# A change to a kernel

A Trainium2 kernel in Tile. Each change is traced through the code before it is run; then its result is given, and at the end why.

## The inputs

From the reference program:

~~~python
D_MODEL = 2048
BATCH = 1
SEQ = 512
DEPTH = 2
MEM_TOKENS = 256
EPS = 1e-6
ROPE_THETA = 10000.0
Q_BLOCK = 128
MLA_HEADS = D_MODEL // 256
QK_NOPE_DIM = 128
QK_ROPE_DIM = 64
QK_HEAD_DIM = QK_NOPE_DIM + QK_ROPE_DIM
V_HEAD_DIM = 128
Q_LORA_RANK = D_MODEL // 4
KV_LORA_RANK = D_MODEL // 8
MLA_WIDTH = MLA_HEADS * V_HEAD_DIM
CONV_WIDTH = D_MODEL // 4
CONV_K = 3
MEM_HEADS = 4
MEM_HEAD_DIM = D_MODEL // 16
MEM_WIDTH = MEM_HEADS * MEM_HEAD_DIM
MIX_WIDTH = MLA_WIDTH + CONV_WIDTH + MEM_WIDTH
IN_SPLITS = (Q_LORA_RANK, KV_LORA_RANK, QK_ROPE_DIM, CONV_WIDTH, CONV_WIDTH, CONV_WIDTH, MEM_WIDTH, MIX_WIDTH)
IN_COLS = Q_LORA_RANK + KV_LORA_RANK + QK_ROPE_DIM + 3 * CONV_WIDTH + MEM_WIDTH + MIX_WIDTH
kernel_name = "hybrid_mla_shortconv_memory_encoder"
_drawn_inputs = setup_inputs
def setup_inputs(seed: int = 0) -> dict:
    key = jax.random.key(seed)
    ks = jax.random.split(key, 16)
    f32 = jnp.float32
    def w(k, shape, fan_in):
        return jax.random.normal(k, shape, f32) * (fan_in ** -0.5)
    def gain(k, shape):
        return 1.0 + 0.02 * jax.random.normal(k, shape, f32)
    x = jax.random.normal(ks[0], (BATCH, SEQ, D_MODEL), f32)
    mem = jax.random.normal(ks[1], (BATCH, MEM_TOKENS, D_MODEL), f32)
    offset = jax.random.randint(ks[2], (BATCH, 1), 0, 4096, dtype=jnp.int32)
    positions = (offset + jnp.arange(SEQ, dtype=jnp.int32)[None, :]).astype(jnp.int32)
    return {
        "x": x,
        "mem": mem,
        "positions": positions,
        "pre_norm_g": gain(ks[3], (DEPTH, D_MODEL)),
        "w_in": w(ks[4], (DEPTH, D_MODEL, IN_COLS), D_MODEL),
        "q_norm_g": gain(ks[5], (DEPTH, Q_LORA_RANK)),
        "w_uq": w(ks[6], (DEPTH, Q_LORA_RANK, MLA_HEADS * QK_HEAD_DIM), Q_LORA_RANK),
        "kv_norm_g": gain(ks[7], (DEPTH, KV_LORA_RANK)),
        "w_ukv": w(ks[8], (DEPTH, KV_LORA_RANK, MLA_HEADS * (QK_NOPE_DIM + V_HEAD_DIM)), KV_LORA_RANK),
        "conv_w": w(ks[9], (DEPTH, CONV_K, CONV_WIDTH), CONV_K),
        "mem_norm_g": gain(ks[10], (DEPTH, D_MODEL)),
        "w_mk": w(ks[11], (DEPTH, D_MODEL, MEM_WIDTH), D_MODEL),
        "w_mv": w(ks[12], (DEPTH, D_MODEL, MEM_WIDTH), D_MODEL),
        "w_o": w(ks[13], (DEPTH, MIX_WIDTH, D_MODEL), MIX_WIDTH),
        "post_norm_g": gain(ks[14], (DEPTH, D_MODEL)),
    }
def setup_inputs(seed=0):
    import zlib
    import numpy as np
    out = dict(_drawn_inputs(seed))
    spreads = {}
    factors = {'q_norm_g': 8.0, 'kv_norm_g': 8.0, 'mem_norm_g': 8.0}
    for name, (base, spread) in spreads.items():
        noise = np.random.default_rng([zlib.crc32(name.encode()), seed]).standard_normal(out[name].shape)
        drawn = base * np.exp(spread * noise) if base else spread * noise
        out[name] = __import__('jax').numpy.asarray(drawn.astype(out[name].dtype))
    for name, factor in factors.items():
        out[name] = (out[name] * factor).astype(out[name].dtype)
    return out
~~~

## The kernel

This version passes the check below. Parts that the changes do not touch are left out, as marked.

~~~python
import concourse.bass as bass
import concourse.tile as tile
from concourse import mybir
from concourse.masks import make_identity
F32 = mybir.dt.float32
F32R = mybir.dt.float32r
I32 = mybir.dt.int32
AF = mybir.ActivationFunctionType
ALU = mybir.AluOpType
AX = mybir.AxisListType
P = 128
D = 2048
S = 512
KT = D // P
NT = S // P
MT = 256
HEADS = 8
NOPE = 128
ROPE = 64
HALF = ROPE // 2
# ... lines 21 to 23 left out
O_Q, O_KV, O_PE = 0, 512, 768
# ... lines 25 to 39 left out
    for _ in range(n):
# ... lines 41 to 51 left out
RAW, PIECES, SLABS = 8, 4, 19
class Unit:
    def __init__(self, key, loads=(), more=None, plus=None, alloc=None, gain=None, keep=None, other=None):
        self.key = key
        self.loads = loads
        self.more = more
        self.plus = plus
        self.alloc = alloc
        self.gain = gain
        self.keep = keep
        self.other = other
        self.behind = None
class Program:
    def __init__(self, nc, raw, hi, lo, ahead=2, loads_ahead=6, more_ahead=5):
# ... lines 66 to 73 left out
        def f():
            self.early = n
            self.load(n)
# ... lines 77 to 79 left out
    def add(self, fn, units=(), room=0.0, ahead=None):
        self.steps.append((list(units), fn, room, self.ahead if ahead is None else ahead))
# ... lines 82 to 92 left out
    def run(self):
        nc = self.nc
        raw, hip, lop = self.pools
# ... lines 96 to 101 left out
        after = {a: b for cs in users.values() for a, b in zip(cs, cs[1:])}
# ... lines 103 to 117 left out
                    t = raw.tile([P, 1024], F32, tag="raw", name=f"wr{len(tiles)}")
# ... lines 119 to 123 left out
                    t = raw.tile([P, 1024], F32, tag="raw", name=f"wr{len(tiles)}")
# ... lines 125 to 148 left out
        def prep(upto):
            while at["prep"] < min(upto, len(seq)):
# ... lines 151 to 165 left out
                if u.alloc is None:
                    hi = hip.tile([P, 1024], F32R, tag="wh", name=f"wh{c}")
                    lo = lop.tile([P, 1024], F32R, tag="wl", name=f"wl{c}")
                else:
                    hi, lo = u.alloc()
# ... lines 171 to 191 left out
        for units, fn, room, ahead in self.steps:
            n = len(units)
            if n:
                load(c + n + self.ahead + self.loads_ahead)
                prep(c + n + ahead)
                keep = [e for e in late[-1:] if e[0] is not None and at["prep"] > c + n]
# ... lines 198 to 208 left out
def encoder(tc, x, mem, positions, pre_norm_g, w_in, q_norm_g, w_uq, kv_norm_g, w_ukv, conv_w,
# ... lines 210 to 218 left out
    raw_p = pool("raw", bufs=RAW, reuse_waits="tile")
    hi_p = pool("hi", bufs=3, reuse_waits="tile")
    lo_p = pool("lo", bufs=3, reuse_waits="tile")
# ... lines 222 to 224 left out
    dram = pool("dram", space=bass.MemoryType.DRAM)
    pr = Program(nc, raw_p, hi_p, lo_p)
    add = pr.add
    G = {}
    n_id = [0]
    def nm(s):
        n_id[0] += 1
        return f"{s}_{n_id[0]}"
    def bank(name="ps", dt=F32):
        return banks.tile([P, 512], dt, tag="bank", name=nm(name))
    def slab(name, dt=F32):
        return slabs.tile([P, D], dt, tag="slab", name=nm(name))
    def scrap(name, w=512, dt=F32):
        return piece.tile([P, 512], dt, tag="piece", name=nm(name))[:, :w]
    def small(w=1, tag="st"):
        return stat.tile([P, w], F32, tag=tag, name=nm(tag))
    def mm3s(items, late=1):
        for turn in ((0, 0), (0, 1) if late == 0 else (1, 0), (1, 0) if late == 0 else (0, 1)):
            for ps, a, b, first, last, kw in items:
                nc.tensor.matmul(ps, a[turn[0]], b[turn[1]], start=first and turn == (0, 0),
                                 stop=last and turn == ((1, 0) if late == 0 else (0, 1)), **kw)
    def split_to(hi, lo, src):
        nc.scalar.copy(hi, src)
        nc.vector.tensor_tensor(lo, src, hi.bitcast(F32), op=ALU.subtract)
    def rsqrt_mean(ssq, n, w=1):
        ms = small(w, "ms")
# ... lines 251 to 256 left out
    def setup():
        ident = scrap("ident", P)
        make_identity(nc, ident)
        identr = const.tile([P, P], F32R, name="identr")
# ... lines 261 to 263 left out
        G.update(ident=identr.bitcast(F32), identr=identr, mhalf=mhalf, junk=const.tile([P, 512], mybir.dt.bfloat16, name="junk"))
# ... lines 265 to 278 left out
        ps = bank("cps")
        nc.tensor.transpose(ps[:, :m], rows, G["ident"][:m, :m])
# ... lines 281 to 310 left out
            def g():
                a2, f, tot = (v["scr"][:, i, :] for i in (1, 3, 4))
                a = v["a1"].bitcast(F32) if hi else a2
                nc.vector.tensor_scalar_mul(v["ti"], a, part)
                nc.vector.scalar_tensor_tensor(f, a, part, v["ti"], op0=ALU.mult, op1=ALU.subtract)
                nc.vector.tensor_tensor(tot, tot, f, op=ALU.add)
# ... lines 317 to 347 left out
    class Left:
# ... lines 349 to 351 left out
        def split(self, name, p, src):
            t = self.ops[name, p] = slab(f"{name}{p}", F32R)
            c = src.shape[-1]
            hi, lo = (t[:, o:o + 1024].rearrange("p (k c) -> p k c", c=c) for o in (0, 1024))
# ... lines 356 to 367 left out
            def f():
                pr.flush()
                fn(*args, **kw)
# ... lines 371 to 386 left out
    def group(left, key, w, block, slot, passes, final, hold=None, by_two=False):
# ... lines 388 to 451 left out
        def products(q, c, tt, ops):
            hi, lo = (a.rearrange("p (j c) -> p j c", j=2) for a in ops)
            pr.until(lambda: left.there(LEFT[q], 2 * c, tt))
            pr.meet((LEFT[q], tt if left.by_tokens else c // 2))
            chained = q == "P4" or q == "P6" and not apart
            return [(bk[q][tt][:, :w], left.stationary(LEFT[q], 2 * c + j, tt), (hi[:, j, :], lo[:, j, :]),
                     c == 0 and j == 0 and not chained, c == 3 and j == 1, {"skip_group_check": True} if chained else {})
                    for j in range(2)]
        def step(q, c):
            def f(*ops):
                if c == 0:
                    banks_for(q)
                if c < 3:
                    mm3s([p for tt in range(2) for p in products(q, c, tt, ops[0])])
                    return
                for tt in range(2):
                    mm3s(products(q, c, tt, ops[0]))
                    pr.flush()
                    ended(q, tt)
            return f
        def two(q, c):
            def f(*ops):
                banks_for(q)
                for tt in range(2):
                    mm3s([p for d in range(2) for p in products(q, c + d, tt, ops[d])])
# ... lines 477 to 479 left out
            def f(*ops):
                if ops:
                    kept[c] = ops[0]
                if tt == 0 and c == 0:
                    pr.flush()
                    banks_for(q)
                mm3s(products(q, c, tt, kept[c]))
                if c == 3:
                    pr.flush()
                    ended(q, tt)
# ... lines 490 to 500 left out
        for k, names in enumerate(passes):
# ... lines 502 to 511 left out
            if by_two and k == 0:
                steps[:2] = [(two(names[0], 0), [unit(names[0], c) for c in range(2)], 0.0, 1)]
            out.append(steps)
        return out
    def row_factor(xt, junk):
        ssq = small()
        nc.scalar.activation(junk, xt, AF.Square, accum_out=ssq)
        return rsqrt_mean(ssq, D)
    def normalise_rows(xt, dst, on=None):
        r = row_factor(xt, dst)
        if on is nc.scalar:
            nc.scalar.activation(dst, xt, AF.Copy, scale=r)
        else:
            nc.vector.tensor_scalar_mul(dst, xt, r)
    def transpose_rows(l, t, src, quarters=range(4), on=None):
        if quarters[0] == 0:
            G[f"hT{t}"] = slab("hT").rearrange("p (k c) -> p k c", c=P)
        hT = G[f"hT{t}"]
        g = G[f"g1_{l}"].rearrange("p (k o) -> p k o", o=1)
        for q in quarters:
            ps = bank("hps")
            for j in range(4):
                nc.tensor.transpose(ps[:, j * P:(j + 1) * P], src[:, (4 * q + j) * P:(4 * q + j + 1) * P], G["ident"])
            if (on or (nc.vector if t < 2 else nc.scalar)) is nc.vector:
                nc.vector.tensor_tensor(hT[:, 4 * q:4 * q + 4, :], ps.rearrange("p (j c) -> p j c", j=4),
                                        g[:, 4 * q:4 * q + 4, :].broadcast_to([P, 4, P]), op=ALU.mult)
            else:
                for j in range(4):
                    nc.scalar.activation(hT[:, 4 * q + j, :], ps[:, j * P:(j + 1) * P], AF.Copy,
                                         scale=g[:, 4 * q + j, :])
# ... lines 542 to 545 left out
    def right_half(tt):
        a, b = G.pop(f"hT{tt}"), G.pop(f"hT{tt + 2}")
# ... lines 548 to 550 left out
    def first_load(t):
        xt = G[f"x{t}"] = slab("x")
        nc.sync.dma_start(xt, x[0, t * P:(t + 1) * P, :])
    def first_factor(t):
        G[f"hs{t}"] = slab("hs")
        G[f"r{t}"] = row_factor(G[f"x{t}"], G[f"hs{t}"])
    def first_rows(t, halves=(0, 1)):
        for h in halves:
            c = slice(h * 1024, (h + 1) * 1024)
            if t < 2:
                nc.vector.tensor_scalar_mul(G[f"hs{t}"][:, c], G[f"x{t}"][:, c], G[f"r{t}"])
            else:
                nc.scalar.activation(G[f"hs{t}"][:, c], G[f"x{t}"][:, c], AF.Copy, scale=G[f"r{t}"])
    def projection(l):
        def block(cols, w):
            def f(h, j, c):
                r = h * 1024 + c * 256
                return w_in[l, r:r + 256, cols[j]:cols[j] + w].rearrange("(a p) c -> p a c", p=P)
            return f
        C = {}
        def own(*names):
            def f():
                for n in names:
                    C[n] = slab(n).rearrange("p (t c) -> p t c", t=NT)
# ... lines 575 to 577 left out
        def fin_u(i, j, tt):
            t = 2 * i + tt
            key = "u", t
            C[key] = C.get(key, 0) + 1
            if C[key] == 2:
                nc.vector.tensor_tensor(C["gc"][:, t, :], C["gc"][:, t, :], C["xi"][:, t, :], op=ALU.mult)
        def fin_g(i, j, tt):
            t = 2 * i + tt
            key = "g", t
            C[key] = C.get(key, 0) + 1
            if j == 1:
                nc.scalar.activation(C["gg"][:, t, :], C["gg"][:, t, :], AF.Silu)
            if C[key] == 2:
                nc.vector.tensor_tensor(C["gb"][:, t, :], C["gb"][:, t, :], C["gg"][:, t, :], op=ALU.mult)
        def own_lat():
            two = [slab("lat") for _ in range(2)]
            C["lat"] = [two[t // 2][:, (t % 2) * 1024:(t % 2) * 1024 + 832] for t in range(NT)]
# ... lines 595 to 607 left out
    def mem_load():
        for t in range(2):
            G[f"mraw{t}"] = slab("mraw")
            nc.sync.dma_start(G[f"mraw{t}"], mem[0, t * P:(t + 1) * P, :])
    def mem_rows():
        for t in range(2):
            hs = slab("mhs")
            normalise_rows(G.pop(f"mraw{t}"), hs)
            G[f"mhs{t}"] = hs
    def mem_turn(q):
        if q % 4 == 0:
            G.setdefault("mT", []).append((slab("mH", F32R), slab("mL", F32R)))
        ps = bank("mps")
        for j in range(2):
            for t in range(2):
                kt = 2 * q + j
                nc.tensor.transpose(ps[:, (2 * j + t) * P:(2 * j + t + 1) * P],
                                    G[f"mhs{t}"][:, kt * P:(kt + 1) * P], G["ident"])
        sl = slice((q % 4) * 512, (q % 4 + 1) * 512)
        split_to(G["mT"][-1][0][:, sl], G["mT"][-1][1][:, sl], ps)
# ... lines 628 to 630 left out
    def mem_reload(i):
        t = slab(("mH", "mL")[i % 2], F32R)
# ... lines 633 to 635 left out
        else:
            G.setdefault("mT", []).append((G.pop("mT half"), t))
    def mem_kt(kt, sl=slice(None)):
        return tuple(t.rearrange("p (k c) -> p k c", c=256)[:, kt % 8, sl] for t in G["mT"][kt // 8])
    def mem_steps(l):
        def unit(name, w, kp):
            return Unit((name, l, kp), [w[kp * 256:(kp + 1) * 256, :].rearrange("(a p) c -> p a c", p=P)],
                        gain=lambda: [G[f"gm_{l}"][:, 2 * kp + a:2 * kp + a + 1] for a in range(2)])
        def keys(kp):
            def f(wk):
                if kp == 0:
                    two = [bank("mk") for _ in range(2)]
                    G["mk"] = [two[i // 2][:, (i % 2) * MT:(i % 2 + 1) * MT] for i in range(4)]
                    G["mv"] = [bank("mv") for _ in range(2)]
                kh, kl = (a.rearrange("p (j c) -> p j c", j=2) for a in wk)
                mm3s([(G["mk"][i], (kh[:, j, i * P:(i + 1) * P], kl[:, j, i * P:(i + 1) * P]), mem_kt(2 * kp + j),
                       kp == 0 and j == 0 and i % 2 == 0, kp == 7 and j == 1, {"skip_group_check": True})
                      for i in range(4) for j in range(2)], 0 if kp else 1)
                if kp == 7:
                    km = G["Km"] = slab("Km", F32R).rearrange("p (s i c) -> p s i c", s=2, i=4)
                    for i in range(4):
                        split_to(km[:, 0, i, :], km[:, 1, i, :], G["mk"][i])
            return f
        def values(kp):
            def f(wv):
                vh, vl = (a.rearrange("p (j c) -> p j c", j=2) for a in wv)
                mm3s([(G["mv"][t], mem_kt(2 * kp + j, slice(t * P, (t + 1) * P)), (vh[:, j, :], vl[:, j, :]),
                       kp == 0 and j == 0, kp == 7 and j == 1, {}) for t in range(2) for j in range(2)])
                if kp < 7:
                    return
                vm = G["Vm"] = slab("Vm", F32R).rearrange("p (s t c) -> p s t c", s=2, t=2)
                for t in range(2):
                    split_to(vm[:, 0, t, :], vm[:, 1, t, :], G["mv"][t])
                G.pop("mT")
                if l > 0:
                    for n in ("Km", "Vm"):
                        d = G[n + "d"] = dram.tile([P, D], F32, name=f"{n}d{l}")
                        nc.gpsimd.dma_start(d, G.pop(n).rearrange("p a b c -> p (a b c)").bitcast(F32))
            return f
        return [s for kp in range(8) for s in ((keys(kp), [unit("mk", w_mk[l], kp)], 0.8),
                                               (values(kp), [unit("mv", w_mv[l], kp)], 0.8))]
    def mem_fetch():
        for n, k in (("Km", 4), ("Vm", 2)):
            t = slab(n, F32R)
            nc.gpsimd.dma_start(t, G[n + "d"])
            G[n] = t.rearrange("p (s i c) -> p s i c", s=2, i=k)
    def turn4(view, j, dst=None):
        ps = bank("tps")
        for t in range(NT):
            nc.tensor.transpose(ps[:, t * P:(t + 1) * P], view(t)[:, j * P:(j + 1) * P], G["ident"])
        return ps
    def y_slab(k):
        if k not in G["ys"]:
            G["ys"][k] = slab("y").rearrange("p (j c) -> p j c", j=4)
        return G["ys"][k]
    def gate_turn(j, view, c):
        def f():
            ps = turn4(view, c)
            nc.scalar.activation(y_slab(j // 4)[:, j % 4, :], ps, AF.Silu)
        return f
    def conv_turn(l, c, C):
        def f():
            u = turn4(lambda t: C["gc"][:, t, :], c)
            y, w = y_slab(2)[:, c, :], G[f"cw{l}"]
            nc.vector.tensor_scalar_mul(y, u, w[:, 1, c:c + 1])
            nc.vector.scalar_tensor_tensor(y[:, 1:], u[:, :S - 1], w[:, 0, c:c + 1], y[:, 1:], op0=ALU.mult, op1=ALU.add)
            nc.vector.scalar_tensor_tensor(y[:, :S - 1], u[:, 1:], w[:, 2, c:c + 1], y[:, :S - 1],
                                           op0=ALU.mult, op1=ALU.add)
            g = turn4(lambda t: C["gb"][:, t, :], c)
            nc.vector.tensor_tensor(y, y, g, op=ALU.mult)
        return f
    def qm_turn(j, C):
        def f():
            if j == 0:
                G["Qm"] = tuple(slab(n, F32R).rearrange("p (i c) -> p i c", i=4) for n in ("QmH", "QmL"))
            ps = turn4(lambda t: C["qm"][:, t, :], j)
            hi, lo = G["Qm"][0][:, j, :], G["Qm"][1][:, j, :]
            nc.scalar.activation(hi, ps, AF.Copy, scale=SC_MEM)
            nc.vector.scalar_tensor_tensor(lo, ps, SC_MEM, hi.bitcast(F32), op0=ALU.mult, op1=ALU.subtract)
        return f
    def normalise(views, n, by=None):
        junk = scrap("junk", n)
        ssq = small(NT, "ssq4")
        for t, v in enumerate(views):
            nc.scalar.activation(junk, v, AF.Square, accum_out=ssq[:, t:t + 1])
        r = rsqrt_mean(ssq, n, NT)
        if by:
            nc.gpsimd.tensor_scalar(r, r, by, None, op0=ALU.mult)
        for t, v in enumerate(views):
# ... lines 725 to 730 left out
    def k_rope(C):
        m = scrap("kpm").rearrange("p (b t s i) -> p b t s i", b=2, t=NT, s=2)
        m1, m2 = m[:, 0], m[:, 1]
        for t in range(NT):
            kp = C["lat"][t][:, O_PE:O_PE + ROPE].rearrange("p (s i) -> p s i", s=2)
            nc.vector.tensor_tensor(m1[:, t], kp, G["cos2"][:, t], op=ALU.mult)
            for s in range(2):
                nc.vector.tensor_tensor(m2[:, t, s, :], kp[:, 1 - s, :], G["sin2"][:, t, s, :], op=ALU.mult)
        nc.vector.tensor_tensor(m1, m1, m2, op=ALU.add)
        kr = m1.rearrange("p t s i -> p t (s i)")
        krA = scrap("krA", dt=F32R).rearrange("p (t d i) -> p t d i", t=NT, d=2)
        krB = scrap("krB", dt=F32R).rearrange("p (t d i) -> p t d i", t=NT, d=2)
        for d in range(2):
            nc.scalar.copy(krA[:, :, d, :], kr)
            nc.vector.tensor_tensor(krB[:, :, d, :], kr, krA[:, :, d, :].bitcast(F32), op=ALU.subtract)
        G["kr"] = krA, krB
    def k_rope_turn():
        kab = slab("KAB", F32R)
        for n, src in enumerate(G["kr"]):
            ps = bank("krps", F32R)
            for t in range(NT):
                nc.tensor.transpose(ps[:, t * P:(t + 1) * P], src[:, t].rearrange("p d i -> p (d i)"), G["identr"])
            nc.scalar.copy(kab[:, n * S:(n + 1) * S], ps.bitcast(F32))
        G["KA"], G["KB"] = kab[:, :S], kab[:, S:2 * S]
    def latent_turn(l, tag, j):
        def f():
            if j == 0:
                if tag == "cq":
                    G["cq"] = tuple(slab(n, F32R).rearrange("p (k c) -> p k c", c=S) for n in ("cqH", "cqL"))
                else:
                    both = slab("ckv", F32R).rearrange("p (s k c) -> p s k c", s=2, k=2)
                    G["ckv"] = both[:, 0], both[:, 1]
            views = G["q" if tag == "cq" else "kv"]
            ps = turn4(lambda t: views[t], j)
            H, L = G[tag]
            g = G[f"{tag}{l}"][:, j:j + 1]
            nc.scalar.activation(H[:, j, :], ps, AF.Copy, scale=g)
            nc.vector.scalar_tensor_tensor(L[:, j, :], ps, g, H[:, j, :].bitcast(F32), op0=ALU.mult, op1=ALU.subtract)
        return f
    def q_rope_steps(l):
        wl = w_uq[l].rearrange("(a p) (h c) -> p a h c", p=P, c=NOPE + ROPE)
        st = {}
        def keep():
            if "w" not in st:
                st["w"] = slab("qrH", F32R), slab("qrL", F32R)
# ... lines 776 to 823 stand in the diff
        ku = Unit(("ukv", l, pair), [w_ukv[l].rearrange("(a p) c -> p a c", p=P)[:, :, pair * 512:(pair + 1) * 512]])
        def two(name):
            return slab(name, F32R).rearrange("p (s i c) -> p s i c", s=2, i=2)
        def fq(i):
            def g(*ch):
                if ch:
                    st["qw"] = ch[0]
                    st["Q"] = two("Q")
                hi, lo = (a[:, i * 512:(i + 1) * 512].rearrange("p (j c) -> p j c", j=4) for a in st["qw"])
                cH, cL = G["cq"]
                ps = bank("qps")
                mm3s([(ps, (hi[:, j, :], lo[:, j, :]), (cH[:, j, :], cL[:, j, :]), j == 0, j == 3, {})
                      for j in range(4)], 0)
                split_to(st["Q"][:, 0, i, :], st["Q"][:, 1, i, :], ps)
            return g
        def fk(i):
            def g(*ch):
                if ch:
                    st["kw"] = tuple(a.rearrange("p (j c) -> p j c", j=2) for a in ch[0])
                    st["K"] = two("K")
                hi, lo = st["kw"]
                cH, cL = G["ckv"]
                ps = bank("kps")
                mm3s([(ps, (hi[:, j, i * 256:i * 256 + P], lo[:, j, i * 256:i * 256 + P]),
                       (cH[:, j, :], cL[:, j, :]), j == 0, j == 1, {}) for j in range(2)], 0)
                split_to(st["K"][:, 0, i, :], st["K"][:, 1, i, :], ps)
            return g
        def fv(b):
            def g():
                if b == 0:
                    st["V"] = slab("V", F32R).rearrange("p (s k c) -> p s k c", s=2, k=NT)
                hi, lo = (a.rearrange("p j (h c) -> p j h c", h=2)[:, :, :, NOPE:] for a in st["kw"])
                cH, cL = G["ckv"]
                ps = bank("vps")
                for i in range(2):
                    sl = slice((2 * b + i) * P, (2 * b + i + 1) * P)
                    mm3s([(ps[:, i * 256:(i + 1) * 256].rearrange("p (h c) -> p h c", h=2),
                           (cH[:, j, sl], cL[:, j, sl]), (hi[:, j], lo[:, j]), j == 0, j == 1, {}) for j in range(2)])
                p3 = ps.rearrange("p (i c) -> p i c", i=2)
                split_to(st["V"][:, 0, 2 * b:2 * b + 2, :], st["V"][:, 1, 2 * b:2 * b + 2, :], p3)
            return g
        return [(fq(0), [qu]), (fq(1), []), (fk(0), [ku]), (fk(1), []), (fv(0), []), (fv(1), [])]
    def head_iters(j, rope, src, keys):
        kts = keys // P
        st = {}
        def score(t):
            def g():
                QH, QL, KH, KL = src()[0]
                sl = slice(t * P, (t + 1) * P)
                ps = bank("sc")[:, :keys]
                nc.tensor.matmul(ps, QH[:, sl], KH, start=True, stop=False)
                nc.tensor.matmul(ps, QL[:, sl], KH, start=False, stop=False)
                if rope is not None:
                    q = G["QR"][rope // 4][:, rope % 4, sl]
                    nc.tensor.matmul(ps, q, G["KA"], start=False, stop=False)
                    nc.tensor.matmul(ps, q, G["KB"], start=False, stop=False)
                nc.tensor.matmul(ps, QH[:, sl], KL, start=False, stop=True)
                nmax = small(1, "nm")
                nc.vector.tensor_reduce(nmax, ps, axis=AX.X, op=ALU.max, negate=True)
                pt = scrap("P", keys)
                tot = small(1, "tot")
# ... lines 885 to 891 stand in the diff
            def g():
                if t % 2 == 0:
                    st["PT"] = slab("PT", F32R).rearrange("p (s k c) -> p s k c", s=2, k=4)
                pt = st.pop(t)
                ps = bank("ptp")[:, :keys]
                for k in range(kts):
                    nc.tensor.transpose(ps[:, k * P:(k + 1) * P], pt[:, k * P:(k + 1) * P], G["ident"])
                sl = slice((t % 2) * P, (t % 2 + 1) * P)
                split_to(st["PT"][:, 0, :kts, sl], st["PT"][:, 1, :kts, sl], ps.rearrange("p (k c) -> p k c", k=kts))
                st["PT", t // 2] = st["PT"]
            return g
        def av(b):
            def g():
                if b == 0:
                    st["o"] = bank("o")
                VH, VL = src()[1]
                PT = st.pop(("PT", b))
                mm3s([(st["o"][:, b * 256:(b + 1) * 256], (VH(k), VL(k)), (PT[:, 0, k, :], PT[:, 1, k, :]),
                       k == 0, k == kts - 1, {}) for k in range(kts)])
                if b == 1:
                    y = G["ys"][j // 4][:, j % 4, :]
                    nc.vector.tensor_tensor(y, st["o"], y, op=ALU.mult)
            return g
        return [((score(t), [], 0.4), trans(t), av(t // 2) if t % 2 else None) for t in range(NT)]
    def mla_head(h, st):
        i = h % 2
        def src():
            Q, K, V = st["Q"], st["K"], st["V"]
            ds = slice(i * P, (i + 1) * P)
            return (Q[:, 0, i], Q[:, 1, i], K[:, 0, i], K[:, 1, i]), (lambda k: V[:, 0, k, ds], lambda k: V[:, 1, k, ds])
        return head_iters(h, h, src, S)
    def mem_head(i):
        def src():
            Q, K, V = G["Qm"], G["Km"], G["Vm"]
            ds = slice(i * P, (i + 1) * P)
            return ((Q[0][:, i], Q[1][:, i], K[:, 0, i], K[:, 1, i]),
                    (lambda k: V[:, 0, k, ds], lambda k: V[:, 1, k, ds]))
        return head_iters(12 + i, None, src, MT)
    def pipeline(its, between):
        n = len(its)
        for k in range(max(n + 6, max(between) + 1)):
            if k < n:
                add(*its[k][0])
            for s in between.get(k, ()):
                add(*s)
            if 0 <= k - 3 < n:
                add(its[k - 3][1])
            if 0 <= k - 5 < n and its[k - 5][2]:
                add(its[k - 5][2])
    def spread(n, steps, start=0.0):
        out = {}
        for k, s in enumerate(steps):
# ... lines 944 to 950 stand in the diff
            add(lambda: pr.defer(3.5, lambda: k_rope(C)))
            for q in range(8):
                add(lambda q=q: mem_turn(q))
                add(gates[q])
                if q:
                    put(ms[2 * q - 2:2 * q - 1])
# ... lines 957 to 979 stand in the diff
            nxt = tail if pair == 3 else spread(6 if pair == 2 else 8, qkv_steps(l, pair + 1, sts[pair + 1]))
            if pair == 2:
                nxt.update(pair2)
            for k, v in nxt.items():
                between[m + 8 * pair + k] = v
        pipeline(its, between)
    def y_blocks(p):
        ys = G["ys"]
        a, b = ys[p], ys[2 + p]
        return a[:, :, :256], b[:, :, :256], a[:, :, 256:], b[:, :, 256:]
    def out_proj(l):
        last = l == depth - 1
        st = {"n": [0] * NT, "og": {}, "ssq": {}}
        def og(t):
            if t not in st["og"]:
                st["og"][t] = slab("og")
                st["ssq"][t] = small(5, f"ssqo{t}")
                nc.gpsimd.memset(st["ssq"][t][:, 4:], EPS)
            return st["og"][t]
        def gains(g):
            def f():
                for j in range(2):
                    st["g", g, j] = scrap("g2")
                    nc.gpsimd.dma_start(st["g", g, j], post_norm_g[l, (2 * g + j) * 512:(2 * g + j + 1) * 512]
                                        .partition_broadcast(P))
            return f
        def block(g):
            def f(h, j, c):
                r = h * 1024 + c * 256
                k = (2 * g + j) * 512
                return w_o[l, r:r + 256, k:k + 512].rearrange("(a p) c -> p a c", p=P)
# ... lines 1011 to 1013 left out
        def fin(g):
            def f(i, j, tt):
                t, k = 2 * i + tt, 2 * g + j
                cs = slice(k * 512, (k + 1) * 512)
                def scale():
                    o = st["og"][t][:, cs]
                    nc.scalar.activation(G["junk"], o, AF.Square, scale=D ** -0.5, accum_out=st["ssq"][t][:, k:k + 1])
                    if last and t == NT - 1 and k == 2:
                        st["o2"] = scrap("o2")
                        nc.vector.tensor_tensor(st["o2"], o, st["g", g, j], op=ALU.mult)
                    else:
                        nc.vector.tensor_tensor(o, o, st["g", g, j], op=ALU.mult)
# ... lines 1026 to 1028 left out
                pr.defer(0.7, scale)
            return f
        def fetch(t):
            def f():
                if last and t < 1:
                    st["pre"] = nc.sync.dma_start(out[0][:P, :], G["src"][:P, :])
                    return
                st.setdefault("x", {})[t] = slab("xr")
                nc.sync.dma_start(st["x"][t], G["src"][t * P:(t + 1) * P, :])
            return f
        hold_n = [0]
        def hold():
            if hold_n[0] % 2 == 0:
                st["hold"] = slab("T4h", F32R), slab("T4l", F32R)
# ... lines 1043 to 1048 left out
    def residual(l, st, t):
        last = l == depth - 1
        rows = slice(t * P, (t + 1) * P)
        og = st["og"][t]
        tot = small(1, "tot2")
        nc.vector.tensor_reduce(tot, st["ssq"][t], axis=AX.X, op=ALU.add)
        r = st["r", t] = small(1, "r2")
        nc.gpsimd.tensor_tensor(r, tot, G["mhalf"][:, :1], op=ALU.pow)
        def part(c, n=1024):
            cs = slice(c, c + n)
            if last and t < 1:
                nc.scalar.activation(og[:, cs], og[:, cs], AF.Copy, scale=st["r", t])
                added = nc.gpsimd.dma_start(out[0][rows, cs], og[:, cs], accum_op=ALU.add)
                tc.add_manual_dep(added.ins, st["pre"].ins.name, mybir.DependencyInfo(
                    mybir.DependencyClass.Sync, mybir.DependencyReason.DATA), reason="the residual is there")
# ... lines 1064 to 1066 left out
            nc.vector.scalar_tensor_tensor(xt[:, cs], o, st["r", t], xt[:, cs], op0=ALU.mult, op1=ALU.add)
# ... lines 1068 to 1071 left out
        def ready():
            G[f"xo{t}"] = st["x"].pop(t), og
        cost = 0.3 if last and t < 1 else 1.2
        pr.defer(cost, lambda: part(0))
        if "o2" in st and t == NT - 1:
# ... lines 1077 to 1083 left out
        def f():
            pr.until(lambda: f"xo{t}" in G)
            xt, og = G[f"xo{t}"]
            G[f"xr{t}"] = row_factor(xt, og)
        return f
    def next_rows(t):
        def f():
            xt, og = G.pop(f"xo{t}")
            nc.scalar.activation(og, xt, AF.Copy, scale=G[f"xr{t}"])
            G[f"hs{t}"] = og
        return f
    def warm(n):
        ps = bank("warm")
        for k in range(n):
            nc.tensor.transpose(ps[:, (k % 4) * P:(k % 4 + 1) * P], G["ident"], G["ident"])
    def put(*passes):
        for steps in passes:
            for s in steps:
                add(*s)
    def weave(steps, extra, every):
        out, extra = [], list(extra)
        for k, s in enumerate(steps):
            out.append(s)
            if (k + 1) % every == 0 and extra:
                out.append(extra.pop(0))
# ... lines 1109 to 1111 left out
        def f():
            pr.flush()
            pr.lag = on
            if on:
                written.enter_context(tc.manual_schedule(
                    engines={mybir.EngineType.DVE, mybir.EngineType.Activation}))
            else:
                written.close()
# ... lines 1120 to 1125 left out
        add(lambda t=t: first_load(t))
        add(lambda t=t: first_factor(t))
# ... lines 1128 to 1136 left out
    for l in range(depth):
# ... lines 1138 to 1142 left out
        turn = [lambda l=l, t=t: transpose_rows(l, t, G[f"hs{t}"]) for t in range(NT)]
# ... lines 1144 to 1158 left out
        else:
            ms = mem_steps(l)
            put(ms[:1])
# ... lines 1162 to 1164 left out
            put(ms[1:2])
            add(next_rows(0))
            put(ms[2:3])
# ... lines 1168 to 1170 left out
            for n in range(16):
# ... lines 1172 to 1177 left out
                put(ms[n + 3:n + 4])
# ... lines 1179 to 1182 left out
        if l == 0:
            put(a[:1])
# ... lines 1185 to 1191 left out
            put(a[1:], b[:1])
            add(turn[2])
            add(lambda: right_half(0))
            put(b[1:3])
            add(turn[3])
            add(lambda: right_half(1))
            put(b[3:])
        else:
            put(a, b)
        add(owns[1])
        put(a1, b1)
        put(*gs[0][2:], *gs[1][2:])
        add(owns[2])
        put(gs[2][0])
        conv = [(conv_turn(l, c, C), []) for c in range(4)]
        put(weave(gs[2][1] + gs[2][2], conv, 2), *gs[2][3:])
        add(owns[3])
        put(*gs[3])
# ... lines 1210 to 1212 left out
        g4 = [s for steps in gs[4] for s in steps]
        put(g4[:4])
        add(lambda l=l, C=C: latents_begin(l, C))
        put(g4[4:8])
        if l > 0:
            add(lambda C=C: k_rope(C))
        put(g4[8:16])
        if l == 0:
            add(mem_load)
            G["mTd"] = dram.tile([4, P, D], F32, name="mTd")
# ... lines 1223 to 1227 left out
        put(weave(g4[16:], more[:11], 1))
        put(more[11:])
        gates = [gate_turn(j, lambda t, C=C, j=j: C["ga0" if j < 4 else "ga1"][:, t, :], j % 4) for j in range(8)]
# ... lines 1231 to 1237 left out
            def f():
                a, b = G["ys"][p], G["ys"][2 + p]
                left = G["left"]
                pr.defer(1.2, lambda: left.split("A11", p, a[:, :, :256]))
                pr.defer(1.2, lambda: left.split("A22", p, b[:, :, 256:]))
                combine(left, p, a[:, :, :256], b[:, :, :256], a[:, :, 256:], b[:, :, 256:])
# ... lines 1244 to 1250 left out
                G["src"], G["dst"] = x[0], dram.tile([S, D], F32, name="xs")
# ... lines 1252 to 1257 left out
        four = {q: [g1[2][4 * c + k][1][0] for c in range(3)] for k, q in ((0, "B22"), (3, "B12"))}
# ... lines 1259 to 1276 left out
def kernel(**inputs):
# ... lines 1278 to 1284 left out
    for name, a in named:
        arrays[f"in_{name}_dram"] = a
        args.append(nc.dram_tensor(f"in_{name}_dram", a.shape, mybir.dt.from_np(a.dtype), kind="ExternalInput").ap())
    args.append(nc.dram_tensor("out_0_dram", (1, S, D), F32, kind="ExternalOutput").ap())
# ... lines 1289 to 1292 left out
~~~

## The check

Each version is built for the chip and then run in the instruction-level simulator with its race detector on. The run must end, and the outputs must be finite and agree with the reference within bounds. A version can fail by a data race, a semaphore race, a deadlock, NaN or inf, wrong values, a read of memory that it has not written, or a refusal by the build. The simulator fills memory that was never written with NaN and refuses most reads of bytes that still belong to an earlier tile. Tile gives a tile its slot at its first write; tiles of one tag take their slots in the order in which the code first writes them, while other ready work may be reordered; a deadlock over slots is found when the kernel is built.

## Change 1, to the kernel above

~~~diff
--- before.py
+++ after.py
@@ -776,48 +776,58 @@
                 return tuple(t[:, :1024] for t in st["w"])
             return tuple(t[:, 1024:] for t in st["w"])
         units = [Unit(("qr", l, kp), [wl[:, 2 * kp + a, :, NOPE:] for a in range(2)], alloc=keep) for kp in range(2)]
-        def products(t):
+        def products(g, x):
             def f(*ch):
                 cH, cL = G["cq"]
-                hi, lo = (a.rearrange("p (j c) -> p j c", j=4) for a in st["w"])
-                ps = st["ps", t] = bank("qr")
-                sl = slice(t * P, (t + 1) * P)
-                mm3s([(ps, (cH[:, k, sl], cL[:, k, sl]), (hi[:, k, :], lo[:, k, :]), k == 0, k == 3, {})
-                      for k in range(4)])
-            return f
-        def rotate(t, sc):
-            q8 = st.pop(("ps", t)).rearrange("p (h s i) -> p h s i", h=HEADS, s=2)
-            m1 = sc[:, :512].rearrange("p (h s i) -> p h s i", h=HEADS, s=2)
-            m2 = sc[:, 512:].rearrange("p (h s i) -> p h s i", h=HEADS, s=2)
-            cos, sin = G["cos2"][:, t], G["sin2"][:, t]
-            for s in range(2):
-                nc.vector.tensor_tensor(m1[:, :, s, :], q8[:, :, s, :],
-                                        cos[:, s:s + 1, :].broadcast_to([P, HEADS, HALF]), op=ALU.mult)
-                nc.vector.tensor_tensor(m2[:, :, s, :], q8[:, :, 1 - s, :],
-                                        sin[:, s:s + 1, :].broadcast_to([P, HEADS, HALF]), op=ALU.mult)
-            nc.vector.tensor_tensor(m1, m1, m2, op=ALU.add)
-            return m1.rearrange("p h s i -> p h (s i)")
-        def rot(t):
-            def g():
-                mr = rotate(t, raw_p.tile([P, 1024], F32, tag="raw", name=nm("rm")))
-                qs = st["qs", t] = raw_p.tile([P, 1024], F32R, tag="raw", name=nm("qs")).rearrange(
-                    "p (h s i) -> p h s i", h=HEADS, s=2)
-                split_to(qs[:, :, 0, :], qs[:, :, 1, :], mr)
-            return g
-        def turn(t):
-            def g():
-                if t == 0:
-                    G["QR"] = [slab("QR", F32R).rearrange("p (h c) -> p h c", c=S) for _ in range(2)]
-                qs = st.pop(("qs", t))
-                for g4 in range(2):
-                    pt = bank("qrt", F32R)
-                    for h in range(4):
-                        nc.tensor.transpose(pt[:, h * P:(h + 1) * P], qs[:, 4 * g4 + h].rearrange("p s i -> p (s i)"),
-                                            G["identr"])
-                    nc.scalar.copy(G["QR"][g4][:, :, t * P:(t + 1) * P],
-                                   pt.bitcast(F32).rearrange("p (h c) -> p h c", h=4))
-            return g
-        return [[(products(t), units if t == 0 else []), (rot(t), [])] for t in range(NT)], [(turn(t), []) for t in range(NT)]
+                hi, lo = (a.rearrange("p (k h c) -> p k h c", k=4, c=ROPE)[:, :, 4 * g:4 * g + 4, x * HALF:(x + 1) * HALF]
+                          for a in st["w"])
+                ps = st["ps", g, x] = bank("qr")
+                mm3s([(ps, (hi[:, k], lo[:, k]), (cH[:, k, :], cL[:, k, :]), k == 0, k == 3, {}) for k in range(4)], 0)
+            return f
+        def rot(g):
+            def f():
+                one, two = st.pop(("ps", g, 0)), st.pop(("ps", g, 1))
+                cos, sin = st["tab"]
+                st["qs", g] = []
+                for a, b, op in ((one, two, ALU.subtract), (two, one, ALU.add)):
+                    m = raw_p.tile([P, 1024], F32, tag="raw", name=nm("rm"))
+                    nc.vector.tensor_tensor(m[:, :S], a, cos, op=ALU.mult)
+                    nc.vector.tensor_tensor(m[:, S:], b, sin, op=ALU.mult)
+                    nc.vector.tensor_tensor(m[:, :S], m[:, :S], m[:, S:], op=op)
+                    qs = raw_p.tile([P, 1024], F32R, tag="raw", name=nm("qs"))
+                    split_to(qs[:, :S], qs[:, S:], m[:, :S])
+                    st["qs", g].append(qs)
+                if g:
+                    nc.scalar.activation(small(1, "nm"), m[:, :1], AF.Exp, scale=0.0)
+            return f
+        def stack(g):
+            def f():
+                qr = slab("QR", F32R)
+                G.setdefault("QR", []).append(qr.rearrange("p (h c) -> p h c", c=S))
+                for x, qs in enumerate(st.pop(("qs", g))):
+                    d = dram.tile([P, 1024], F32, name=nm("qsd"))
+                    nc.gpsimd.dma_start(d, qs.bitcast(F32))
+                    for s in range(2):
+                        r = s * ROPE + x * HALF
+                        nc.gpsimd.dma_start(qr[r:r + HALF, :].rearrange("p (h c) -> p h c", c=S),
+                                            d[:, s * S:(s + 1) * S].rearrange("(h i) c -> i h c", i=HALF))
+            return f
+        def tables_here():
+            tab = raw_p.tile([P, 1024], F32, tag="raw", name=nm("tab"))
+            st["tab"] = tab[:, :S], tab[:, S:]
+            if l:
+                nc.sync.dma_start(tab, G["tabd"])
+                return
+            for v, src in zip(st["tab"], (G["cos2"], G["sin2"])):
+                ps = bank("tab")
+                for t in range(NT):
+                    nc.tensor.transpose(ps[:, t * P:(t + 1) * P], src[:, t, 1:, :].broadcast_to([P, 4, HALF]), G["ident"])
+                nc.scalar.copy(v, ps)
+            G["tabd"] = dram.tile([P, 1024], F32, name="tabd")
+            nc.gpsimd.dma_start(G["tabd"], tab)
+        G.pop("QR", None)
+        return ([[(products(g, x), units if g + x == 0 else [])] + ([(rot(g), [])] if x else []) for g in range(2)
+                 for x in range(2)], [(stack(g), []) for g in range(2)], (tables_here, []))
     def qkv_steps(l, pair, st):
         wl = w_uq[l].rearrange("(a p) (h c) -> p a h c", p=P, c=NOPE + ROPE)
         qu = Unit(("uq", l, pair), [wl[:, :, 2 * pair + i, :NOPE] for i in range(2)])
@@ -885,7 +895,10 @@
                 nc.scalar.activation(pt, ps, AF.Exp, bias=nmax, accum_out=tot)
                 rec = small(1, "rec")
                 nc.vector.reciprocal(rec, tot)
-                nc.scalar.activation(pt, pt, AF.Copy, scale=rec)
+                if rope is None and t % 2:
+                    nc.vector.tensor_scalar_mul(pt, pt, rec)
+                else:
+                    nc.scalar.activation(pt, pt, AF.Copy, scale=rec)
                 st[t] = pt
             return g
         def trans(t):
@@ -944,7 +957,7 @@
             out.setdefault(int(n * start + k * n * (1 - start) / len(steps)), []).append(s)
         return out
     def mixer(l, C, gates, pair2, tail):
-        rope, turns = q_rope_steps(l)
+        rope, stacks, here = q_rope_steps(l)
         if l == 0:
             ms = [(f, u, 1.0) for f, u, _ in mem_steps(l)]
             add(tables)
@@ -957,23 +970,23 @@
                 if q == 5:
                     add(pr.settle)
                     add(k_rope_turn)
+                    add(*here)
                 if q > 5:
-                    put(rope[q - 6], turns[q - 7:q - 6])
+                    put(rope[q - 6])
                 if q:
                     put(ms[2 * q - 1:2 * q])
-            put(rope[2], turns[1:2], ms[14:15], rope[3], turns[2:3], ms[15:])
+            put(rope[2], stacks[:1], ms[14:15], rope[3], ms[15:], stacks[1:])
         else:
             add(mem_fetch)
+            add(*here)
             for t in range(NT):
-                put([(g, []) for g in gates[2 * t:2 * t + 2]], rope[t])
-            put(turns[:1])
+                put([(g, []) for g in gates[2 * t:2 * t + 2]], rope[t], stacks[:1] if t == 2 else [])
+            put(stacks[1:])
         sts = [{} for _ in range(4)]
         qkv = qkv_steps(l, 0, sts[0])
         its = [it for i in range(4) for it in mem_head(i)]
         m = len(its)
         between = spread(m, qkv)
-        for k, s in enumerate(turns[3:] if l == 0 else turns[1:]):
-            between[k] = between.get(k, []) + [s]
         for pair in range(4):
             for i in range(2):
                 its += mla_head(2 * pair + i, sts[pair])
~~~

### Trace

1. The hunks, in order.
 - `q_rope_steps`: `products(g, x)` now computes transposed rope queries, 4 heads x 32 rows by 512 tokens, one `bank` each.
 - `rot(g)`: two "raw" `rm` and two "raw" `qs` tiles per group, plus a dummy Exp into tag "nm".
 - `stack(g)`: two DRAM tiles, one slab "QR" per group, SWDGE copies, and an append to `G["QR"]`.
 - `tables_here`: a "raw" tile `tab`, two banks in layer 0, and a DRAM copy `tabd`.
 - `G.pop("QR", None)` in the body of `q_rope_steps`.
 - `score`: for odd `t` of memory heads, the scaling of `pt` moves to VectorE.
 - `mixer`: new order of `rope`, `stacks` and `here`; the late `turns` leave `between`.

2. `products`: each half of `st["w"]` is 2048 wide, viewed as k=4, h=8, c=64. For g=1, x=1 the slice is heads 4..7, columns 32..63, giving 4*32 = 128 stationary columns. The moving operand `cH[:, k, :]` has 512 columns, so the output fills one 2 KiB bank. With `late=0` the order is (0,0), (0,1), (1,0). Start falls on k=0 of the first turn, stop on k=3 of the last. One group per bank; this closes.

3. Rotation: does it keep the signs? `k_rope` multiplies half `1 - s` by `sin2[s]`, so the half s=1 holds +sin. `src[:, t, 1:, :]` takes s=1, repeated for 4 heads, which gives table row h*32+i. The loop forms one*cos - two*sin, then two*cos + one*sin. Each `tensor_tensor` has at most one PSUM input, as the Trainium skill's PSUM page requires. The mathematics closes.

4. `stack`: destination row r = s*64 + x*32: hi at 0 and 32, lo at 64 and 96. The removed turn put "(s i)" with i=64 on the partitions, the same order. The source `"(h i) c -> i h c"` on DRAM is [32, 4, 512], and the destination view is [32, 4, 512]. Partitions come from dim 0 on the SBUF side. F32 to F32R is a cast, and it is issued from gpsimd, which the Trainium skill's DMA page requires. Closed.

5. Raw slots: can `tab` starve eight slots? Steps with units load 6 units beyond those prepared. At `rot(0)`: 6 loads + `tab` + `rm` = 8, so `qs` wants a ninth. One load can be prepared early, since "wh" has 3 buffers and 2 units are waiting. That preparation does not read `qs`. After that the first DMA in `stack(0)` frees each `qs`, since it depends on that `qs` alone. This holds if ACT and DVE may be reordered there. Where `manual_schedule` is switched on is left out, so this stays possible only.

6. Dummy Exp: `m[:, :1]` is written before it is read, scale 0.0 gives 1, and the result has no reader. The VectorE scaling of `pt` has the same operands as the ACT one. Both close.

7. `G["QR"]`: when does the pop run, and when do the appends? `mixer` calls `q_rope_steps(l)` directly while it is collecting steps with `add`. `stack`'s `f` runs when `Program.run` walks `self.steps`. Is there one run after the layer loop, or one per layer? The call is in lines left out. The printed step bodies bind their loop variables, as in `add(lambda l=l, C=C: latents_begin(l, C))` and `turn = [lambda l=l, t=t: ...]`. `run` also chains units over all steps, and layer-keyed units such as `("uq", l, pair)` need distinct keys in one list. This is a single run after both layers are collected.

8. Trip by trip under that order.
 - Collecting, l=0: pop, nothing there. Collecting, l=1: pop, still nothing.
 - Running l=0: `stack(0)` makes [A0], `stack(1)` makes [A0, A1]. Heads read `G["QR"][rope // 4]`: indices 0 and 1, correct.
 - Running l=1: `setdefault` returns the old list. `stack(0)` makes [A0, A1, B0], `stack(1)` makes [A0, A1, B0, B1]. Heads 0..3 read A0 and heads 4..7 read A1.
 
 The removed code assigned a fresh list, `G["QR"] = [slab(...) ...]`, at run time in each layer; the append does not.

9. What becomes of A0 and A1? A Tile release depends on all accessors of the tile, so the layer 1 reads keep both slabs live from layer 0's mixer into layer 1's. This is not a stale-byte read, because the slots are not released. B0 and B1 are written and never read.

10. Do the 19 slabs bear two extra ones over that span? A left operand (256 tokens by K=1024, hi and lo) is two slabs (`left.split(..., p, ...)` with p = 0, 1). A seven-product scheme has seven left operands, 14 slabs if all are resident. Late in layer 1's projection the live results are `lat` (2), `gm`, `qm`, the conv result's `y` slab, `ga0` and `ga1`: 7 slabs. 14 + 7 is above the 19 of `SLABS`, so some left operands must be released before the last results are written, and the pool is likely full. Layer 0's output projection holds left operands, four `og` and `xr` slabs, similarly full. With A0 and A1 held the demand is about 21.

11. Can the two be released to let it move? Their last readers are layer 1's scores, which need `cq`, `K` and the projection results, and these need the slabs being waited for. First writes of one tag keep code order, so nothing bypasses the blocked slab. That is a cycle. The exact left residency is in omitted lines, so the count is an estimate.

12. Weighing. The stale list is firm given one run. If the slabs had room, layer 1 would score with layer 0's rope queries, finite but wrong. The pool appears sized exactly, though, and a slot cycle is met when the kernel is built, before any value exists. Step 5's raw pressure, if it bites, is also a slot deadlock. The forecast is a deadlock at build over slabs, with wrong values as the next candidate.

Verdict before the run: it deadlocks (chance of passing: 6 in 100).

### Result

The version was refused by the build.

~~~text
AssertionError: matmul: the stationary operand (lhsT) lowers to [[256, 128], [0, 4], [1, 32]], which must be a [K, M] pattern with exactly one free dimension (got 3 dims including the partition dim); slice or rearrange lhsT so its free dims merge (the compiler back end: "RHS AP can only have one free dimension")
  line 1303, in kernel: encoder(tc, *args)
  line 1286, in encoder: pr.run()
  line 201, in run: fn(*[outs.pop(c + i) for i in range(n)])
  line 824, in tables_here: nc.tensor.transpose(ps[:, t * P:(t + 1) * P], src[:, t, 1:, :].broadcast_to([P, 4, HALF]), G["ident"])
~~~

## Trying a fix

The message's operand is `src[:, t, 1:, :].broadcast_to([P, 4, HALF])`: 128 partitions at step 256, then heads [0, 4] and columns [1, 32]. A stationary operand may have one free dimension; steps 0 and 1 do not merge. `products`, added by the same change, slips alike: `hi[:, k]` is [64, 4], [1, 32], which step 2 accepted by counting 128 columns. Contiguous copies would cure both. `tab` itself can hold each repeated block before the transposed result overwrites it. The weights take two `scrap` tiles per product, sparing slabs and "raw" slots and leaving the unseen loader alone. The traceback's `pr.run()` in `encoder` also supports step 7, so steps 7 and 8's stale `G["QR"]` is mended by starting a list at g = 0.

~~~diff
--- before.py
+++ after.py
@@ -780,8 +780,12 @@
             def f(*ch):
                 cH, cL = G["cq"]
-                hi, lo = (a.rearrange("p (k h c) -> p k h c", k=4, c=ROPE)[:, :, 4 * g:4 * g + 4, x * HALF:(x + 1) * HALF]
-                          for a in st["w"])
+                hi, lo = scrap("qrwH", dt=F32R), scrap("qrwL", dt=F32R)
+                for a, b, copy in zip((hi, lo), st["w"], (nc.scalar.copy, nc.vector.tensor_copy)):
+                    copy(a.rearrange("p (k h c) -> p k h c", k=4, c=HALF),
+                         b.bitcast(F32).rearrange("p (k h c) -> p k h c", k=4, c=ROPE)[:, :, 4 * g:4 * g + 4,
+                                                                                      x * HALF:(x + 1) * HALF])
                 ps = st["ps", g, x] = bank("qr")
-                mm3s([(ps, (hi[:, k], lo[:, k]), (cH[:, k, :], cL[:, k, :]), k == 0, k == 3, {}) for k in range(4)], 0)
+                mm3s([(ps, (hi[:, k * P:(k + 1) * P], lo[:, k * P:(k + 1) * P]), (cH[:, k, :], cL[:, k, :]),
+                       k == 0, k == 3, {}) for k in range(4)], 0)
             return f
         def rot(g):
@@ -804,5 +808,5 @@
             def f():
                 qr = slab("QR", F32R)
-                G.setdefault("QR", []).append(qr.rearrange("p (h c) -> p h c", c=S))
+                G["QR"] = (G["QR"] if g else []) + [qr.rearrange("p (h c) -> p h c", c=S)]
                 for x, qs in enumerate(st.pop(("qs", g))):
                     d = dram.tile([P, 1024], F32, name=nm("qsd"))
@@ -822,9 +826,10 @@
                 ps = bank("tab")
                 for t in range(NT):
-                    nc.tensor.transpose(ps[:, t * P:(t + 1) * P], src[:, t, 1:, :].broadcast_to([P, 4, HALF]), G["ident"])
+                    vt = v[:, t * P:(t + 1) * P]
+                    nc.vector.tensor_copy(vt.rearrange("p (h i) -> p h i", h=4), src[:, t, 1:, :].broadcast_to([P, 4, HALF]))
+                    nc.tensor.transpose(ps[:, t * P:(t + 1) * P], vt, G["ident"])
                 nc.scalar.copy(v, ps)
             G["tabd"] = dram.tile([P, 1024], F32, name="tabd")
             nc.gpsimd.dma_start(G["tabd"], tab)
-        G.pop("QR", None)
         return ([[(products(g, x), units if g + x == 0 else [])] + ([(rot(g), [])] if x else []) for g in range(2)
                  for x in range(2)], [(stack(g), []) for g in range(2)], (tables_here, []))
~~~

Every stationary operand in the changed lines is now 128 columns at step 1, and each layer reads its own two QR slabs. The copies move values already rounded, so they stay exact. Two of the four "piece" tiles are taken per product, at a place where the rope key pieces should be free. The main risk is the raw pressure of trace step 5, where `tab` makes a ninth tile; a deadlock there remains quite possible. Chance of passing: 52 in 100.

The patched version passed the check.

The patched version passes, so both layers now build and agree with the reference; it was not run on a chip. The patch cures the fault for the check. It gives up reading the weights in place: each product takes two copies and two "piece" tiles. Splitting the loads by `x` in `units` is another place, if the left-out loader takes four loads. No run tested the `products` or `G["QR"]` hunks alone, and the "piece" forecast guessed at left-out lines.

## Why change 1 failed

The deciding rule comes from the build's message: a stationary operand has exactly one free dimension, and for a TensorE transpose the data is that operand. Before the change these lines kept to it. The removed `turn` flattened "p s i -> p (s i)" on contiguous columns, and the removed `products` had the contiguous `cH[:, k, sl]` as its stationary side, with the weights moving. The build met `tables_here` first because `mixer` adds `*here` at `q == 5` and `rope[q - 6]` only from `q > 5`. A refusal at `products` was not run.

On a chip. The build refuses this version, so no program exists and nothing reaches a chip.

The trace in hindsight. Step 2 closed on 128 stationary columns, assuming that a right count makes a legal operand. Step 3 read `src[:, t, 1:, :]` only for its signs and its row order, and never tested the broadcast as a TensorE operand. The kept `k_rope_turn` hinted at the form: it flattens with "p d i -> p (d i)" before its transpose.

Steps 7 and 8 reason soundly about the stale list, and the traceback's `pr.run()` in `encoder` fits one run. No run shows that fault alone, since the patched version mends it together with the operands. The slab deadlock of steps 10 and 11 rests on an estimate and was not run with the stale list in place. Step 12 made it the forecast, and that was wrong: the build refused an operand, which step 12 did not weigh. Step 5's raw-slot worry did not come true: the patched version keeps the `tab`, `rm` and `qs` tiles and builds.

To carry over. When a change feeds a sliced or broadcast view to a matmul's stationary side or to a TensorE transpose, write out its [step, count] pairs and check that the free dimensions merge into one; the right column count does not show it.
